# A change to a kernel

A Trainium2 kernel in raw Bass. Each change is traced through the code before it is run; then its result is given, and at the end why.

## The inputs

From the reference program:

~~~python
D_MODEL = 2048
BATCH = 1
SEQ = 256
DEPTH = 1
DEC_BATCH = 8
DEC_SEQ = 4
PAST_LEN = 2048
PAGE_SIZE = 128
A_HEADS = 8
A_DK = 128
A_DV = 128
A_KEY_WIDTH = A_HEADS * A_DK
A_WIDTH = A_HEADS * A_DV
HGRN_CHUNK = 64
B_HEADS = 16
B_KV_HEADS = 4
B_GROUP = B_HEADS // B_KV_HEADS
B_HD = 64
B_WIDTH = B_HEADS * B_HD
B_KV_WIDTH = B_KV_HEADS * B_HD
WINDOW = 128
ATTN_SCALE = 1.0 / math.sqrt(B_HD)
NEG_LOGIT = -1e30
LB_FLOOR = 1e-20
N_BUCKETS = 32
MAX_DISTANCE = 128
MIX_WIDTH = A_WIDTH + B_WIDTH
SPLIT_POINTS = (A_KEY_WIDTH,
                2 * A_KEY_WIDTH,
                2 * A_KEY_WIDTH + A_WIDTH,
                2 * A_KEY_WIDTH + 2 * A_WIDTH,
                2 * A_KEY_WIDTH + 2 * A_WIDTH + B_WIDTH,
                2 * A_KEY_WIDTH + 2 * A_WIDTH + B_WIDTH + B_KV_WIDTH)
IN_WIDTH = 2 * A_KEY_WIDTH + 2 * A_WIDTH + B_WIDTH + 2 * B_KV_WIDTH
D_FF = ((8 * D_MODEL // 3 + 255) // 256) * 256
RMS_EPS = 1e-6
_drawn_inputs = setup_inputs
def setup_inputs(seed: int = 0) -> dict:
    key = jax.random.key(seed)
    ks = jax.random.split(key, 20)
    w = min(WINDOW, PAST_LEN)
    def nrm(k, shape, scale):
        return scale * jax.random.normal(k, shape, jnp.float32)
    return {
        'x_prompt': nrm(ks[0], (BATCH, SEQ, D_MODEL), 1.0),
        'x_sample': nrm(ks[1], (DEC_BATCH, DEC_SEQ, D_MODEL), 1.0),
        'cache_k': nrm(ks[2], (DEPTH, DEC_BATCH, w, B_KV_HEADS, B_HD), 1.0),
        'cache_v': nrm(ks[3], (DEPTH, DEC_BATCH, w, B_KV_HEADS, B_HD), 1.0),
        'state_hgrn': nrm(ks[4], (DEPTH, DEC_BATCH, A_HEADS, A_DK, A_DV), 0.5),
        'norm_mix': 1.0 + nrm(ks[5], (DEPTH, D_MODEL), 0.02),
        'w_in': nrm(ks[6], (DEPTH, D_MODEL, IN_WIDTH), D_MODEL ** -0.5),
        'lower_bounds': 1.0 + nrm(ks[7], (DEPTH, A_KEY_WIDTH), 0.1),
        'hgrn_norm': 1.0 + nrm(ks[8], (DEPTH, A_DV), 0.02),
        'q_norm': 1.0 + nrm(ks[9], (DEPTH, B_HD), 0.02),
        'k_norm': 1.0 + nrm(ks[10], (DEPTH, B_HD), 0.02),
        'attn_sinks': nrm(ks[11], (DEPTH, B_HEADS), 0.5),
        'rel_bias_table': nrm(ks[12], (N_BUCKETS, B_HEADS), 0.5),
        'w_out': nrm(ks[13], (DEPTH, MIX_WIDTH, D_MODEL), MIX_WIDTH ** -0.5),
        'norm_ffn': 1.0 + nrm(ks[14], (DEPTH, D_MODEL), 0.02),
        'w_gate': nrm(ks[15], (DEPTH, D_MODEL, D_FF), D_MODEL ** -0.5),
        'w_up': nrm(ks[16], (DEPTH, D_MODEL, D_FF), D_MODEL ** -0.5),
        'w_down': nrm(ks[17], (DEPTH, D_FF, D_MODEL), D_FF ** -0.5),
    }
def setup_inputs(seed=0):
    import zlib
    import numpy as np
    out = dict(_drawn_inputs(seed))
    spreads = {}
    factors = {'hgrn_norm': 6.212, 'q_norm': 26.227, 'attn_sinks': 82.73, 'norm_ffn': 4.018}
    for name, (base, spread) in spreads.items():
        noise = np.random.default_rng([zlib.crc32(name.encode()), seed]).standard_normal(out[name].shape)
        drawn = base * np.exp(spread * noise) if base else spread * noise
        out[name] = __import__('jax').numpy.asarray(drawn.astype(out[name].dtype))
    for name, factor in factors.items():
        out[name] = (out[name] * factor).astype(out[name].dtype)
    return out
~~~

## The kernel

This version passes the check below. Parts that the changes do not touch are left out, as marked.

~~~python
import math
from contextlib import ExitStack
import numpy as np
import concourse.bass as bass
from concourse import mybir
F32 = mybir.dt.float32
F32R = mybir.dt.float32r
U8 = mybir.dt.uint8
ALU = mybir.AluOpType
ACT = mybir.ActivationFunctionType
AX = mybir.AxisListType
P = 128
# ... lines 13 to 17 left out
T = TP + TS
# ... lines 19 to 45 left out
S_AT = 14
# ... lines 47 to 52 left out
S_HN = 45
# ... lines 54 to 56 left out
KEYS_FIRST = [8, 9, 0, 1, 2, 3, 4, 5, 6, 7]
# ... lines 58 to 86 left out
def layer_kernel(nc, x_prompt, x_sample, cache_k, cache_v, state_hgrn, norm_mix, w_in, lower_bounds, hgrn_norm,
# ... lines 88 to 98 left out
    with ExitStack() as ctx:
        def sb(name, shape, dt=F32):
            return ctx.enter_context(nc.sbuf_tensor(name, shape, dt))
        def sem(name):
            return ctx.enter_context(nc.semaphore(name))
# ... lines 104 to 157 left out
        ms_q = reg_qkf[:, 0:8 * T]
        ms_k = reg_qkf[:, 14 * T:16 * T]
        ms_h = reg_qkf[:, 16 * T:24 * T]
# ... lines 161 to 215 left out
        rt_done = sem("rt_done")
# ... lines 217 to 224 left out
        qk_root = sem("qk_root")
        qk_normed = sem("qk_normed")
# ... lines 227 to 259 left out
        sp_copied = sem("sp_copied")
        so_done = sem("so_done")
        so_copied = sem("so_copied")
        lb_sub = sem("lb_sub")
        lb_exp = sem("lb_exp")
        f_sig = sem("f_sig")
        k_made = sem("k_made")
        q_sig = sem("q_sig")
        q_made = sem("q_made")
        i_copied = sem("i_copied")
        g_sig = sem("g_sig")
        g_made = sem("g_made")
        v_t = sem("v_t")
        v_tokd = sem("v_tokd")
        lv_done = sem("lv_done")
        lv_kept = sem("lv_kept")
        lv_next = sem("lv_next")
        at_zero = sem("at_zero")
        s0_in = [sem(f"s0_in{i}") for i in range(4)]
        kv_t = sem("kv_t")
        kv_copied = sem("kv_copied")
        v_owned = sem("v_owned")
        sm_o = sem("sm_o")
        sm_own = sem("sm_own")
        o_taken = sem("o_taken")
        own_taken = sem("own_taken")
        o_t = sem("o_t")
        sm_oc = sem("sm_oc")
        sm_st = sem("sm_st")
        s0_new = sem("s0_new")
        s0_out = [sem(f"s0_out{i}") for i in range(4)]
        po_done = sem("po_done")
        po_copied = sem("po_copied")
        ktp_done = sem("ktp_done")
        ktp_copied = sem("ktp_copied")
        ps_done = sem("ps_done")
        ps_copied = sem("ps_copied")
        ps_out = sem("ps_out")
# ... lines 298 to 303 stand in the diff
        hl_done = sem("hl_done")
        x_added = sem("x_added")
        sq2_done = sem("sq2_done")
        ssq2_done = sem("ssq2_done")
        xgh_done = sem("xgh_done")
        xgl_done = sem("xgl_done")
        rstd2_done = sem("rstd2_done")
        gate_scaled = sem("gate_scaled")
        gate_silu = sem("gate_silu")
        gate_ready = sem("gate_ready")
        inner_done = sem("inner_done")
        innerh_done = sem("innerh_done")
        innerl_done = sem("innerl_done")
        down_added = sem("down_added")
        yt_done = sem("yt_done")
        yt_copied_a = sem("yt_copied_a")
        yt_copied_v = sem("yt_copied_v")
        y_out = sem("y_out")
        outs = sem("outs")
        n_outs = [0]
        def out_dma(eng, dst, src):
            eng.dma_start(dst, src).then_inc(outs, 16)
            n_outs[0] += 1
        block = ctx.enter_context(nc.Block())
        def units_through(s):
            return s + 1 if s < S_O else U_O + 2 * (s - S_O + 1)
        def units_ffn(c, i, down):
            if down:
                return U_FFN + 8 * (min(c + 2, NCH)) \
                    + 16 * c + 4 * (i + 1)
            if c < 2:
                return U_FFN + 8 * c + i + 1
            return U_FFN + 8 * c + 16 * (c - 1) + i + 1
        def gu_slab(c):
            return S_FFN + 8 * c + 4 * max(c - 1, 0)
        def dn_slab(c):
            return S_FFN + 8 * min(c + 2, NCH) + 4 * c
        def ffn_walk(gate_up, down):
# ... lines 342 to 504 left out
        def _(act):
            seq = [0]
            def link(ins):
                seq[0] += 1
                ins.then_inc(act_seq, 1)
                act.wait_ge(act_seq, seq[0])
# ... lines 511 to 532 left out
                    nc.scalar.activation(xT[:, k, :], x_slot[k % 6], ACT.Copy).then_inc(xt_copied_a, 1)
            def root(n, rows):
                act.wait_ge(ms_done, n)
                nc.scalar.activation(rows, rows, ACT.Sqrt).then_inc(rt_done, 1)
            def lower_bound():
                act.wait_ge(lb_sub, 1)
                nc.scalar.activation(lbs[:, 2, :], lbs[:, 1, :], ACT.Exp).then_inc(lb_exp, 1)
            def evacuate(s):
                if s < S_F:
                    if s < 10:
                        act.wait_ge(qkv_done, s + 1)
                        if s >= 2:
                            act.wait_ge(qk_ssq, s - 1)
                        src = reg_g[:, s, :] if s < 8 else kvT[:, s - 8, :]
                        nc.scalar.activation(tmp[:, s % 2, :], src, ACT.Square).then_inc(qk_sq, 1)
                elif s < S_Q:
                    h = s - S_F
                    act.wait_ge(z_made, h + 1)
                    nc.scalar.activation(k_a[:, h, :], f_a[:, h, :], ACT.Sigmoid, scale=-1.0)
                    nc.scalar.activation(f_a[:, h, :], f_a[:, h, :], ACT.Sigmoid).then_inc(f_sig, 1)
                elif s < S_I:
                    h = s - S_Q
                    act.wait_ge(z_made, AH + h + 1)
                    if h >= 2:
                        act.wait_ge(q_made, h - 1)
                    nc.scalar.activation(sig[:, h % 2, :], q_a[:, h, :], ACT.Sigmoid).then_inc(q_sig, 1)
                elif s < S_G:
                    h = s - S_I
                    if h == 0:
                        act.wait_ge(so_done, 1)
                    if h >= 2:
                        act.wait_ge(v_t, h - 1)
                    act.wait_ge(is_made, h + 1)
                    nc.scalar.activation(iT[:, h % 2, 0:TP], acc[bank_in(s)][:, 0:TP], ACT.Copy).then_inc(i_copied, 1)
                elif s < S_O:
                    h = s - S_G
                    act.wait_ge(z_made, 2 * AH + h + 1)
                    if h >= 2:
# ... lines 571 to 577 stand in the diff
                        nc.scalar.activation(k_both[HD * half:HD * half + HD, k, :], src, ACT.Copy)\
                            .then_inc(k_copied, 1)
            def token_major():
                act.wait_ge(vk_t, 1)
                nc.scalar.activation(v_tok[:, 0:2, :], mx[:, 0, :].rearrange("p (j c) -> p j c", j=2), ACT.Copy)\
                    .then_inc(vk_tok, 1)
                act.wait_ge(vk_t, 2)
                act.wait_ge(spilled, 16)
                nc.scalar.activation(k_tok[:, 0, :], mx[:, 2, 0:256], ACT.Copy)
                nc.scalar.activation(v_tok[0:TS, 2, :], mx[0:TS, 1, 0:256], ACT.Copy).then_inc(vk_tok, 1)
                nc.scalar.activation(k_tok[0:TS, 1, :], mx[0:TS, 1, 256:512], ACT.Copy).then_inc(vk_tok, 1)
            def exps(n):
                j = n % 2
                cols = slice(0, 2 * WIN) if j else slice(WIN, 2 * WIN)
                act.wait_ge(sc_max, n + 1)
                nc.scalar.activation(st[:, n % 2, 2, :], st[:, n % 2, 2, :], ACT.Exp)
                for h in range(G):
                    sc = scores[:, n % 2, h, cols]
                    ins = nc.scalar.activation(sc, sc, ACT.Exp, bias=st[:, n % 2, 1, h:h + 1],
                                               accum_out=st[:, n % 2, 3, h:h + 1])
                ins.then_inc(sc_exp, 1)
            def probs_copy(n):
                j = n % 2
                act.wait_ge(pt_done, n + 1)
                if n >= 1:
                    act.wait_ge(pv_done, n)
                for blk in range(1 - j, 2):
                    ins = nc.scalar.activation(probs_t[:, blk], mx[:, 2 + blk, :].rearrange("p (h t) -> p h t", h=G),
                                               ACT.Copy)
                ins.then_inc(pt_copied, 1)
            def out_high(n):
                k, j = divmod(n, 2)
                act.wait_ge(pv_done, n + 1)
# ... lines 611 to 616 stand in the diff
                        src = reg_g[HD * (g % 2):HD * (g % 2) + HD, 2 * k + g // 2, TP:T]
                        dst = q_rows[HD * (k % 2):HD * (k % 2) + HD, k, :, LB * g:LB * g + LB]
                        nc.scalar.activation(dst, src.rearrange("p (b l) -> p b l", b=NB), ACT.Copy)\
                            .then_inc(qr_done, 1)
                act.wait_ge(sc_biased, 2 * KVH)
                for n in range(2):
                    nc.scalar.activation(kT_cache[:, n, :, WIN:NK], kvT[:, 0:2, TP:T], ACT.Copy).then_inc(kn_copied, 1)
            def s_exps():
                act.wait_ge(ss_max, 1)
                nc.scalar.activation(s_st[:, 2, :], s_st[:, 2, :], ACT.Exp)
                for b in range(NB):
                    ins = nc.scalar.activation(s_scores[:, b, :], s_scores[:, b, :], ACT.Exp,
                                               bias=s_st[:, 1, b:b + 1], accum_out=s_st[:, 3, b:b + 1])
                ins.then_inc(ss_exp, 1)
            def s_probs_copy(n):
                act.wait_ge(sp_t, n + 1)
                nc.scalar.activation(s_probs_t[:, 4 * n:4 * n + 4, :],
                                     mx[:, 2 * n, :].rearrange("p (b m) -> p b m", b=4), ACT.Copy)
                nc.scalar.activation(s_new_t[:, 4 * n:4 * n + 4, :],
                                     mx[0:TS, 2 * n + 1, :].rearrange("p (b m) -> p b m", b=4), ACT.Copy)\
                    .then_inc(sp_copied, 1)
            def s_out_copy():
                act.wait_ge(so_done, 1)
                src = mx[0:HD, 0, :].rearrange("p (k b m) -> p k b m", k=KVH, b=NB)
                dst = s_out.rearrange("p (k m) (b l) -> p k m b l", k=KVH, b=NB)
                for g in range(G):
                    ins = nc.scalar.activation(dst[HD * (g % 2):HD * (g % 2) + HD, :, g // 2],
                                               src[:, :, :, LB * g:LB * g + LB], ACT.Copy)
                ins.then_inc(so_copied, 1)
                act.wait_ge(so_copied, 1)
                nc.scalar.activation(mix_h[:, :, TP:T], s_out, ACT.Copy).then_inc(so_copied, 1)
            def v_copy(h):
                if h == 0:
                    act.wait_ge(outs, 16 * TOKEN_OUTS)
                act.wait_ge(v_t, h + 1)
                for j in range(2):
                    ins = nc.scalar.activation(v_a[:, j, P * h:P * h + P], sp_bank[0][:, P * j:P * j + P], ACT.Copy,
# ... lines 654 to 674 left out
            def h_squares(heads):
# ... lines 676 to 678 left out
                for h in heads:
# ... lines 680 to 682 left out
            def h_high(heads):
                act.wait_ge(unit_done, S_O)
                for h in heads:
                    act.wait_ge(h_gated, h + 1)
                    nc.scalar.activation(act_h[:, h, :], q_a[:, h, :], ACT.Copy).then_inc(hh_done, 1)
# ... lines 688 to 710 left out
            for s in range(S_FFN):
                if 0 <= s - S_AT < 8:
                    high(s - 1 + WH, units_through(s - 1))
                if 0 <= s - S_AT - 2 < 8:
                    out_high(s - S_AT - 2)
                if 0 <= s - S_AT < 8:
                    exps(s - S_AT)
                    evacuate(s - 1)
                if 0 <= s - S_AT - 1 < 8:
                    probs_copy(s - S_AT - 1)
                if s == S_LB:
                    lower_bound()
                if s == S_QKN - 2:
                    root(2, ms_q)
                if s == S_QKN - 1:
                    root(3, ms_k)
                if s == S_QKN:
                    k_halves()
                if s == S_QKN + 1:
                    token_major()
                if s == S_SA - 1:
                    q_to_rows()
                if s == S_SA + 2:
                    s_exps()
                if s == S_SA + 4:
                    s_probs_copy(0)
                    s_probs_copy(1)
                    s_out_copy()
                if 0 <= s - S_PO < 4:
                    prompt_out_copy(2 * (s - S_PO))
                    prompt_out_copy(2 * (s - S_PO) + 1)
                if 0 <= s - S_VT < AH:
                    v_copy(s - S_VT)
                if s in (S_SM + 4, S_SM + 8):
                    sampled_out_copy((s - S_SM) // 4 - 1)
                if s in (S_SM, S_SM + 4):
                    sampled_keys_copy((s - S_SM) // 4)
                if 0 <= s - S_PS < 4:
                    prompt_state_copies(s - S_PS)
                if s == S_HN:
                    h_squares(range(2, 6))
# ... lines 752 to 759 stand in the diff
                    evacuate(s)
                if s == S_HN - 1:
                    h_squares(range(0, 2))
                if s >= S_FFN - 4:
                    for m in (2 * (s - S_FFN + 4), 2 * (s - S_FFN + 4) + 1):
                        x2_high(m)
                if s < S_FFN - 1:
                    high(s + WH, units_through(s))
            for m in range(8, KD):
                x2_high(m)
            high(S_FFN - 1 + WH, U_FFN)
            root(5, rstd2)
            def gate_up(c):
                for i in range(GU):
                    t, up = divmod(i, 2)
                    n = c * FC + t
                    if not up:
                        act.wait_ge(gate_scaled, n + 1)
                        nc.scalar.activation(tmp[:, 2 + t % 2, :], tmp[:, t % 2, :], ACT.Silu).then_inc(gate_silu, 1)
                    else:
                        act.wait_ge(inner_done, n + 1)
                        nc.scalar.activation(mix_h[:, FC * (c % 2) + t, :], tmp[:, 4 + t % 2, :], ACT.Copy)\
                            .then_inc(innerh_done, 1)
                    ahead(gu_slab(c) + i, units_ffn(c, i, False))
            def ahead(s, units):
                if s + WH >= N_SLABS:
                    return
                high(s + WH, units)
            def down(c):
                for i in range(DN):
                    ahead(dn_slab(c) + i, units_ffn(c, i, True))
            def y_copies(q):
                act.wait_ge(yt_done, q + 1)
                for j in (0, 2):
                    rows = P if j < 2 else TS
                    nc.scalar.activation(xtok[0:rows, j, 512 * q:512 * q + 512], mx[0:rows, j, :], ACT.Copy)\
                        .then_inc(yt_copied_a, 1)
# ... lines 797 to 800 left out
        def _(dve):
            seq = [0]
            def link(ins):
                seq[0] += 1
                ins.then_inc(dve_seq, 1)
                dve.wait_ge(dve_seq, seq[0])
# ... lines 807 to 812 left out
            def mean_square(rows, ps, width, n):
                nc.vector.tensor_scalar(rows, ps, 1.0 / width, EPS, ALU.mult, ALU.add).then_inc(ms_done, 1)
                dve.wait_ge(rt_done, n)
            def norm1():
# ... lines 817 to 838 left out
                link(nc.vector.reciprocal(rs, rs))
# ... lines 840 to 845 left out
            def lower_bound():
                x, d, e, r = (lbs[:, n, :] for n in range(4))
                link(nc.vector.tensor_copy(r, x))
                nc.vector.tensor_tensor(d, x, r, ALU.subtract).then_inc(lb_sub, 1)
                dve.wait_ge(lb_exp, 1)
                link(nc.vector.reciprocal(r, e))
                link(nc.vector.tensor_tensor(e, e, r, ALU.mult))
                link(nc.vector.tensor_tensor(e, e, e, ALU.subtract))
                link(nc.vector.tensor_scalar(x, e, LB_FLOOR, None, ALU.max))
                link(nc.vector.tensor_scalar(d, e, -1.0, 1.0, ALU.mult, ALU.add))
# ... lines 856 to 858 left out
            def bias_of_rows():
                dve.wait_ge(lut_done, 2)
                nc.vector.tensor_copy(s_bias, mx[:, 2, 0:132])
                nc.vector.tensor_copy(head_g[:, 3:4], mx[:, 2, 132:133]).then_inc(lut_copied, 1)
                link(nc.vector.tensor_scalar(head_g[:, 0:1], head_g[:, 0:1], SCALE, None, ALU.mult))
            def evacuate(s):
                ps = acc[bank_in(s)][:, 0:T]
                dve.wait_ge(unit_done, s + 1)
                if S_I <= s < S_G:
                    nc.vector.tensor_tensor(i_s[:, s - S_I, :], ps[:, TP:T], rstd1[:, TP:T], ALU.mult)\
                        .then_inc(is_made, 1)
                    return
                if s < S_F:
                    dst = reg_g[:, s, :] if s < 8 else kvT[:, s - 8, :]
                elif s < S_Q:
                    dst = f_a[:, s - S_F, :]
                elif s < S_I:
                    dst = q_a[:, s - S_Q, :]
                else:
                    dst = reg_g[:, s - S_G, :]
                nc.vector.tensor_tensor(dst, ps, rstd1[:, :], ALU.mult).then_inc(qkv_done if s < S_F else z_made, 1)
            def finish(s):
                if S_F <= s < S_Q:
                    h = s - S_F
                    dve.wait_ge(f_sig, h + 1)
                    nc.vector.tensor_scalar(f_a[:, h, :], f_a[:, h, :], lbs[:, 1, h:h + 1], lbs[:, 0, h:h + 1],
                                            ALU.mult, ALU.add)
                    nc.vector.tensor_scalar(k_a[:, h, :], k_a[:, h, :], lbs[:, 1, h:h + 1], None, ALU.mult)\
                        .then_inc(k_made, 1)
                elif S_Q <= s < S_I:
                    h = s - S_Q
                    dve.wait_ge(q_sig, h + 1)
                    nc.vector.tensor_tensor(q_a[:, h, :], q_a[:, h, :], sig[:, h % 2, :], ALU.mult).then_inc(q_made, 1)
                elif S_G <= s < S_O:
                    h = s - S_G
                    dve.wait_ge(g_sig, h + 1)
                    nc.vector.tensor_tensor(reg_g[:, h, :], reg_g[:, h, :], sig[:, h % 2, :], ALU.mult)\
                        .then_inc(g_made, 1)
            def qk_mean(i):
                dst = ms_q[:, T * i:T * i + T] if i < 8 else ms_k[:, T * (i - 8):T * (i - 7)]
# ... lines 899 to 913 stand in the diff
                k, j = divmod(n, 2)
                cols = slice(0, 2 * WIN) if j else slice(WIN, 2 * WIN)
                width = 2 * WIN if j else WIN
                sc = scores[:, n % 2, :, cols]
                mneg, es = st[:, n % 2, 1, :], st[:, n % 2, 2, :]
                dve.wait_ge(sc_done, n + 1)
                dve.wait_ge(bias_in[k % 2], 64 * (k // 2 + 1))
                if n >= 2:
                    dve.wait_ge(pt_done, n - 1)
                ps = mx[:, 0:2, :].rearrange("p a (b s) -> p (a b) s", b=2)[:, :, 0:width]
                nc.vector.tensor_tensor(sc, ps, bias_buf[k % 2][:, :, cols], ALU.add).then_inc(sc_biased, 1)
                dve.wait_ge(sc_biased, n + 1)
                link(nc.vector.tensor_reduce(st[:, n % 2, 0, :], sc, AX.X, ALU.max))
                if n == 0:
                    dve.wait_ge(sinks_in, 16)
                sk = sinks[:, G * k:G * k + G].rearrange("p (gg par) -> p par gg", par=2)
                mx4 = st[:, n % 2, 0, :].rearrange("p (par gg) -> p par gg", par=2)
                link(nc.vector.tensor_tensor(mx4, mx4, sk, ALU.max))
                nc.vector.tensor_tensor(es.rearrange("p (par gg) -> p par gg", par=2), sk, mx4, ALU.subtract)
                nc.vector.tensor_scalar(mneg, st[:, n % 2, 0, :], -1.0, None, ALU.mult).then_inc(sc_max, 1)
            def softmax_back(n):
                dve.wait_ge(sc_exp, n + 1)
                link(nc.vector.tensor_tensor(st[:, n % 2, 3, :], st[:, n % 2, 3, :], st[:, n % 2, 2, :], ALU.add))
                nc.vector.reciprocal(st[:, n % 2, 4, :], st[:, n % 2, 3, :]).then_inc(sc_inv, 1)
            def out_low(n):
                k, j = divmod(n, 2)
                dve.wait_ge(mixh_done, n + 1)
                nc.vector.tensor_tensor(mix_l[:, 2 * k:2 * k + 2, P * j:P * j + P],
                                        mx[:, 2, 0:256].rearrange("p (m t) -> p m t", m=2),
                                        mix_h[:, 2 * k:2 * k + 2, P * j:P * j + P].bitcast(F32),
                                        ALU.subtract).then_inc(mixl_done, 1)
            def s_bias_place():
                dve.wait_ge(qr_zero, 2)
                for b in range(NB):
                    nc.vector.tensor_copy(s_bias_new[:, b, LB * b:LB * b + LB], s_bias[:, WIN:WIN + LB])\
                        .then_inc(sb_new, 1)
            def keys_copy(i):
# ... lines 951 to 968 left out
            def s_softmax_front():
                dve.wait_ge(ss_biased, 3)
                link(nc.vector.tensor_reduce(s_st[:, 0, :], s_scores, AX.X, ALU.max))
                link(nc.vector.tensor_scalar(s_st[:, 0, :], s_st[:, 0, :], head_g[:, 3:4], None, ALU.max))
# ... lines 973 to 975 left out
            def s_softmax_back():
                dve.wait_ge(ss_exp, 1)
                link(nc.vector.tensor_tensor(s_st[:, 3, :], s_st[:, 3, :], s_st[:, 2, :], ALU.add))
                link(nc.vector.reciprocal(s_st[:, 4, :], s_st[:, 3, :]))
# ... lines 980 to 1010 left out
            def level_up(lv):
# ... lines 1012 to 1027 left out
                link(nc.vector.tensor_tensor(k_l, k_l, fa, ALU.mult))
# ... lines 1029 to 1041 left out
                                        ALU.mult).then_inc(lv_next, 1)
            def sampled_take(u):
                g, p = divmod(u, 4)
                dve.wait_ge(sm_o, u + 1)
                for bb in range(2):
                    ps = sp_bank[1][:, P * bb:P * bb + P]
                    mine = own[:, 2 * p + bb:2 * p + bb + 1]
                    if p == 0 and bb == 0:
                        if g:
                            dve.wait_ge(o_t, g)
                        link(nc.vector.tensor_scalar(o_tok, ps, mine, None, ALU.mult))
                    else:
                        ins = nc.vector.scalar_tensor_tensor(out=o_tok, in0=ps, scalar=mine, in1=o_tok, op0=ALU.mult,
                                                             op1=ALU.add)
                        if bb == 0:
                            link(ins)
                ins.then_inc(o_taken, 1)
                dve.wait_ge(o_taken, u + 1)
                if p == 1:
                    dve.wait_ge(sm_own, g + 1)
                    nc.vector.tensor_tensor(o_tok, sp_bank[3][:, 0:P], o_tok, ALU.add).then_inc(own_taken, 1)
                    dve.wait_ge(own_taken, g + 1)
            def new_states(u):
                g, p = divmod(u, 4)
                dve.wait_ge(s0_in[u % 4], 32 * (u // 4 + 1))
                dve.wait_ge(sm_st, u + 1)
                for hh in range(HG):
                    for bb in range(2):
                        t = TP + LB * (2 * p + bb)
                        s = s0[:, u % 4, hh, bb, :]
                        ins = nc.vector.scalar_tensor_tensor(
                            out=s, in0=s, scalar=f_a[:, HG * g + hh, t:t + 1],
                            in1=sp_bank[hh][:, P * bb:P * bb + P], op0=ALU.mult, op1=ALU.add)
                    ins.then_inc(s0_new, 1)
            def h_mean(heads):
                for h in heads:
                    dve.wait_ge(h_ssq, h + 1)
                    if h == 0:
# ... lines 1080 to 1088 stand in the diff
                    nc.vector.tensor_tensor(q_a[:, h, :], q_a[:, h, :], reg_g[:, h, :], ALU.mult).then_inc(h_gated, 1)
                def lows(h):
                    dve.wait_ge(hh_done, h + 1)
# ... lines 1092 to 1097 stand in the diff
                    gate(h)
                for h in heads:
                    lows(h)
            def add_unit(u):
                m = u % 16
                if u == 0:
                    dve.wait_ge(reloaded, 16)
                if u >= 16:
                    dve.wait_ge(x_added, m + 1)
                dve.wait_ge(unit_done, U_O + u + 1)
                nc.vector.tensor_tensor(xT[:, m, :], acc[(U_O + u) % 4][:, 0:T], xT[:, m, :], ALU.add)\
                    .then_inc(x_added, 1)
            def x2_low(m):
                dve.wait_ge(xgh_done, m + 1)
                nc.vector.scalar_tensor_tensor(out=act_l[:, x2_place(m), :], in0=xT[:, m, :],
                                               scalar=gains[:, 1, m:m + 1],
                                               in1=act_h[:, x2_place(m), :].bitcast(F32),
                                               op0=ALU.mult, op1=ALU.subtract).then_inc(xgl_done, 1)
            norm1()
            for s in range(S_FFN):
                if 0 <= s - S_AT < 8:
                    softmax_front(s - S_AT)
                if 0 <= s - S_AT - 2 < 8:
                    out_low(s - S_AT - 2)
                if 0 <= s - S_AT < 8:
                    evacuate(s - 1)
                    low(s - 1 + WL, units_through(s - 1))
                    softmax_back(s - S_AT)
                    finish(s - 1)
                if s == S_LB:
                    lower_bound()
# ... lines 1129 to 1141 stand in the diff
                    bias_of_rows()
                if s == S_SA - 1:
                    s_bias_place()
                if S_SA <= s <= S_SA + 1:
                    keys_copy(2 * (s - S_SA))
                    keys_copy(2 * (s - S_SA) + 1)
                if s == S_SA + 1:
                    s_bias_add(0)
                if s == S_SA + 2:
                    s_bias_add(1)
                    s_bias_add(2)
                    s_softmax_front()
                    s_softmax_back()
                if s == S_SA + 4:
                    s_out_low()
                if 0 <= s - S_LV < 8:
                    level_merge(s - S_LV)
                if 0 <= s - S_SM - 1 < NU:
                    new_states(s - S_SM - 1)
                    finish(s - 1)
                if 0 <= s - S_LV < 8:
                    next_level(s - S_LV)
                if 0 <= s - S_SM - 1 < NU:
                    low(s - 1 + WL, units_through(s - 1))
                if s == S_LV + 8:
                    cross_copy()
                if 0 <= s - S_SM < NU:
                    sampled_take(s - S_SM)
                if s == S_HN + 1:
# ... lines 1171 to 1180 stand in the diff
                    evacuate(s)
                if S_O <= s:
                    for u in (2 * (s - S_O), 2 * (s - S_O) + 1):
                        add_unit(u)
                if s >= S_FFN - 4:
                    for m in (2 * (s - S_FFN + 4), 2 * (s - S_FFN + 4) + 1):
                        x2_low(m)
                if not (S_SM <= s < S_SM + NU or s == S_FFN - 1):
                    low(s + WL, units_through(s))
                    finish(s)
            for m in range(8, KD):
                x2_low(m)
            low(S_FFN - 1 + WL, U_FFN)
            dve.wait_ge(ssq2_done, 1)
            mean_square(rstd2, mx[:, 0, 0:T], D, 5)
            nc.vector.reciprocal(rstd2, rstd2).then_inc(rstd2_done, 1)
            dve.wait_ge(rstd2_done, 1)
            def gate_up(c):
                for i in range(GU):
                    t, up = divmod(i, 2)
                    n = c * FC + t
                    ps = acc[bank_gu(i)][:, 0:T]
                    dve.wait_ge(unit_done, units_ffn(c, i, False))
                    if not up:
                        if n >= 2:
                            dve.wait_ge(gate_silu, n - 1)
                        nc.vector.tensor_tensor(tmp[:, t % 2, :], ps, rstd2, ALU.mult).then_inc(gate_scaled, 1)
                        dve.wait_ge(gate_silu, n + 1)
                        nc.vector.tensor_tensor(tmp[:, 2 + t % 2, :], tmp[:, 2 + t % 2, :], rstd2, ALU.mult)\
                            .then_inc(gate_ready, 1)
                    else:
                        dve.wait_ge(gate_ready, n + 1)
                        if n >= 2:
                            dve.wait_ge(innerl_done, n - 1)
                        nc.vector.tensor_tensor(tmp[:, 4 + t % 2, :], ps, tmp[:, 2 + t % 2, :], ALU.mult)\
                            .then_inc(inner_done, 1)
                        dve.wait_ge(innerh_done, n + 1)
# ... lines 1218 to 1244 left out
        def _(pe):
# ... lines 1246 to 1282 left out
                for l in range(LB):
                    mm(mx[:, 2, 0:132], rows_of[:, P * l:P * l + P], by_dist[:, 127 - l:127 - l + 132],
                       start=(l == 0), stop=(l == LB - 1))
                for l in range(LB):
                    ins = mm(mx[:, 2, 132:133], rows_of[:, P * l:P * l + P], sink_col,
                             start=(l == 0), stop=(l == LB - 1))
                ins.then_inc(lut_done, 1)
            def passes(bank, s, k, cols, a_hi, a_lo, between, place=lambda i: i):
                w_h = wh[:, s % WH, :].rearrange("p (k c) -> p k c", k=k)
                w_l = wl[:, s % WL, :].rearrange("p (k c) -> p k c", k=k)
                out = acc[bank][:, 0:T]
                for i in range(k):
                    mm(out, w_h[:, i, cols], a_hi[:, place(i), :], start=(i == 0), stop=False)
                    mm(out, w_h[:, i, cols], a_lo[:, place(i), :], start=False, stop=False)
                between()
                for i in range(k):
                    ins = mm(out, w_l[:, i, cols], a_hi[:, place(i), :], start=False, stop=(i == k - 1))
                ins.then_inc(unit_done, 1)
            def passes_as_they_come(bank, s, high_sem, low_sem, between, place=lambda i: i):
                w_h = wh[:, s % WH, :].rearrange("p (k c) -> p k c", k=KD)
                w_l = wl[:, s % WL, :].rearrange("p (k c) -> p k c", k=KD)
                out = acc[bank][:, 0:T]
                for i in range(KD):
                    pe.wait_ge(high_sem, i + 1)
                    mm(out, w_h[:, i, :], act_h[:, place(i), :], start=(i == 0), stop=False)
                between()
                for i in range(KD):
                    mm(out, w_l[:, i, :], act_h[:, place(i), :], start=False, stop=False)
                for i in range(KD):
                    pe.wait_ge(low_sem, i + 1)
                    ins = mm(out, w_h[:, i, :], act_l[:, place(i), :], start=False, stop=(i == KD - 1))
                ins.then_inc(unit_done, 1)
            def qk_squares(i):
                pe.wait_ge(qk_sq, i + 1)
                if i >= 2:
                    pe.wait_ge(qk_kept, i - 1 if i < 9 else 7)
                if i == 9:
                    pe.wait_ge(ms_done, 2)
                mm(mx[:, i % 2, 0:T], pairs, tmp[:, i % 2, :], start=True, stop=True).then_inc(qk_ssq, 1)
            def token_major():
                pe.wait_ge(qkv_done, 12)
                pe.wait_ge(qk_normed, 10)
                for c in range(2):
                    for j in range(2):
                        ins = nc.tensor.transpose(mx[:, 0, 256 * j + P * c:256 * j + P * c + P],
                                                  kvT[:, 2 + c, P * j:P * j + P], ident)
                ins.then_inc(vk_t, 1)
                for c in range(2):
                    nc.tensor.transpose(mx[0:TS, 1, P * c:P * c + P], kvT[:, 2 + c, TP:T], ident)
                    nc.tensor.transpose(mx[0:TS, 1, 256 + P * c:256 + P * c + P], kvT[:, c, TP:T], ident)
                    ins = nc.tensor.transpose(mx[:, 2, P * c:P * c + P], kvT[:, c, P:TP], ident)
                ins.then_inc(vk_t, 1)
            def prompt_scores(n):
# ... lines 1336 to 1346 stand in the diff
                    ins = mm(mx[:, par, 256 * gg:256 * gg + width], reg_g[half, 2 * k + gg, P * j:P * j + P],
                             k_both[half, k, 0:width], start=True, stop=True)
                ins.then_inc(sc_done, 1)
            def probs_transpose(n):
                j = n % 2
                pe.wait_ge(sc_probs, n + 1)
                if n:
                    if n % 2:
                        pe.wait_ge(mixl_done, n)
                    pe.wait_ge(pt_copied, n)
                else:
                    pe.wait_ge(vk_tok, 3)
                for blk in range(1 - j, 2):
                    for h in range(G):
                        ins = nc.tensor.transpose(mx[:, 2 + blk, P * h:P * h + P],
                                                  scores[:, n % 2, h, P * blk:P * blk + P], ident)
                ins.then_inc(pt_done, 1)
            def prompt_out(n):
                k, j = divmod(n, 2)
                pe.wait_ge(pt_copied, n + 1)
                if n:
                    pe.wait_ge(mixl_done, n)
                for g in range(G):
                    par, gg = g % 2, g // 2
                    for blk in range(1 - j, 2):
                        ins = mm(mx[HD * par:HD * par + HD, 2, P * gg:P * gg + P],
                                 v_tok[:, j - 1 + blk, HD * k:HD * k + HD],
                                 probs_t[:, blk, 2 * par + gg, :], start=(blk == 1 - j), stop=(blk == 1))
                ins.then_inc(pv_done, 1)
            def sampled_scores(i):
                if i == 0:
                    pe.wait_ge(pt_copied, 2 * KVH)
                    pe.wait_ge(mixl_done, 2 * KVH)
                    pe.wait_ge(qr_done, 16)
                    pe.wait_ge(kn_copied, 2)
                else:
                    pe.wait_ge(kc_copied, i)
# ... lines 1384 to 1535 left out
            def h_squares(heads):
                pe.wait_ge(po_copied, AH)
                for h in heads:
# ... lines 1539 to 1547 left out
            def at_start(s):
# ... lines 1549 to 1554 left out
                if 0 <= s - S_AT < 8:
                    prompt_scores(s - S_AT)
                if 0 <= s - S_AT - 2 < 8:
                    prompt_out(s - S_AT - 2)
# ... lines 1559 to 1573 left out
                if s in (S_HN, S_HN + 1):
                    h_squares(range(4 * (s - S_HN), 4 * (s - S_HN) + 2))
            def in_the_middle(s):
# ... lines 1577 to 1580 left out
                if 0 <= s - S_AT - 1 < 8:
                    probs_transpose(s - S_AT - 1)
# ... lines 1583 to 1596 left out
                if s in (S_HN, S_HN + 1):
                    h_squares(range(4 * (s - S_HN) + 2, 4 * (s - S_HN) + 4))
# ... lines 1599 to 1618 left out
            for s in range(S_FFN):
                at_start(s)
                pe.wait_ge(high_done, s + 1)
                def low_parts(first):
                    if first:
# ... lines 1624 to 1647 left out
            def gate_up(c):
                for i in range(GU):
# ... lines 1650 to 1662 left out
                    first = c == 0 and i == 0
                    def between():
                        if first:
                            x2_ssq()
                        pe.wait_ge(low_done, s + 1)
                    if first:
# ... lines 1669 to 1723 left out
def kernel(**inputs):
# ... lines 1725 to 1734 left out
    for name, a in zip(("small", "masks", "bucket", "rows"), constants()):
        arrays[f"const_{name}_dram"] = a
        args.append(nc.dram_tensor(f"const_{name}_dram", a.shape, _mybir.dt.from_np(a.dtype), kind="ExternalInput").ap())
    for i, shape in enumerate(_OUTS):
# ... lines 1739 to 1742 left out
~~~

## The check

Each version is built for the chip and then run in the instruction-level simulator with its race detector on. The run must end, and the outputs must be finite and agree with the reference within bounds. A version can fail by a data race, a semaphore race, a deadlock, NaN or inf, wrong values, a read of memory that it has not written, or a refusal by the build. The simulator fills memory that was never written with NaN and refuses most reads of bytes that still belong to an earlier tile.

## Change 1, to the kernel above

~~~diff
--- before.py
+++ after.py
@@ -298,6 +298,7 @@
         h_sq = sem("h_sq")
         h_ssq = sem("h_ssq")
         h_kept = sem("h_kept")
+        h_inv = sem("h_inv")
         h_normed = sem("h_normed")
         h_gated = sem("h_gated")
         hh_done = sem("hh_done")
@@ -571,7 +572,7 @@
                         act.wait_ge(g_made, h - 1)
                     nc.scalar.activation(sig[:, h % 2, :], reg_g[:, h, :], ACT.Sigmoid).then_inc(g_sig, 1)
             def k_halves():
-                act.wait_ge(qk_normed, 10)
+                act.wait_ge(qk_normed, 4)
                 for k in range(KVH):
                     src = kvT[HD * (k % 2):HD * (k % 2) + HD, k // 2, :]
                     for half in range(2):
@@ -611,6 +612,7 @@
                 nc.scalar.activation(mix_h[:, 2 * k:2 * k + 2, P * j:P * j + P],
                                      mx[:, 2, 0:256].rearrange("p (m t) -> p m t", m=2), ACT.Copy).then_inc(mixh_done, 1)
             def q_to_rows():
+                act.wait_ge(qk_normed, 10)
                 act.wait_ge(qr_zero, 2)
                 for k in range(KVH):
                     for g in range(G):
@@ -752,8 +754,8 @@
                 if s == S_HN + 1:
                     h_squares(range(6, 8))
                     root(4, ms_h)
-                if s in (S_HN + 2, S_HN + 3):
-                    h_high(range(4 * (s - S_HN - 2), 4 * (s - S_HN - 1)))
+                if S_HN + 2 <= s < S_HN + 6:
+                    h_high(range(2 * (s - S_HN - 2), 2 * (s - S_HN - 1)))
                 if S_AT <= s + 1 < S_AT + 8:
                     continue
                 if s < S_O:
@@ -899,15 +901,15 @@
                 dve.wait_ge(qk_ssq, i + 1)
                 nc.vector.tensor_scalar(dst, mx[:, i % 2, 0:T], 1.0 / HD, EPS, ALU.mult, ALU.add)\
                     .then_inc(ms_done if i in (7, 9) else qk_kept, 1)
-            def qk_inverse(n, ms):
-                dve.wait_ge(rt_done, n)
-                nc.vector.reciprocal(ms, ms).then_inc(qk_root, 1)
-                dve.wait_ge(qk_root, n - 1)
-            def qk_norm(tiles):
-                for i in tiles:
+            def qk_norm(first, tiles):
+                invs = [ms_q[:, T * i:T * i + T] if i < 8 else ms_k[:, T * (i - 8):T * (i - 7)] for i in tiles]
+                dve.wait_ge(rt_done, 3 if tiles[0] >= 8 else 2)
+                for inv in invs:
+                    nc.vector.reciprocal(inv, inv).then_inc(qk_root, 1)
+                for n, (i, inv) in enumerate(zip(tiles, invs)):
+                    dve.wait_ge(qk_root, first + n + 1)
                     dst = reg_g[:, i, :] if i < 8 else kvT[:, i - 8, :]
                     g = head_g[:, 0:1] if i < 8 else head_g[:, 1:2]
-                    inv = ms_q[:, T * i:T * i + T] if i < 8 else ms_k[:, T * (i - 8):T * (i - 7)]
                     nc.vector.scalar_tensor_tensor(out=dst, in0=dst, scalar=g, in1=inv, op0=ALU.mult, op1=ALU.mult)\
                         .then_inc(qk_normed, 1)
             def softmax_front(n):
@@ -1080,9 +1082,10 @@
                         dve.wait_ge(ps_done, AH // 2)
                     nc.vector.tensor_scalar(ms_h[:, T * h:T * h + T], mx[:, h % 4, 0:T], 1.0 / P, EPS, ALU.mult,
                                             ALU.add).then_inc(ms_done if h == AH - 1 else h_kept, 1)
-            def h_inverse():
+            def h_inverse(heads):
                 dve.wait_ge(rt_done, 4)
-                link(nc.vector.reciprocal(ms_h, ms_h))
+                for h in heads:
+                    nc.vector.reciprocal(ms_h[:, T * h:T * h + T], ms_h[:, T * h:T * h + T]).then_inc(h_inv, 1)
             def h_out(heads):
                 def gate(h):
                     dve.wait_ge(h_normed, h + 1)
@@ -1092,6 +1095,7 @@
                     nc.vector.tensor_tensor(act_l[:, h, :], q_a[:, h, :], act_h[:, h, :].bitcast(F32),
                                             ALU.subtract).then_inc(hl_done, 1)
                 for h in heads:
+                    dve.wait_ge(h_inv, h + 1)
                     nc.vector.scalar_tensor_tensor(out=q_a[:, h, :], in0=q_a[:, h, :], scalar=head_g[:, 2:3],
                                                    in1=ms_h[:, T * h:T * h + T], op0=ALU.mult, op1=ALU.mult)\
                         .then_inc(h_normed, 1)
@@ -1129,13 +1133,12 @@
                 if 3 <= s <= 11:
                     qk_mean(s - 3)
                 if s == S_QKN - 1:
-                    qk_inverse(2, ms_q)
-                    qk_norm(range(0, 4))
+                    qk_norm(0, (0, 1))
                     qk_mean(9)
                 if s == S_QKN:
-                    qk_inverse(3, ms_k)
-                    qk_norm(KEYS_FIRST[:2])
-                    qk_norm(range(4, 8))
+                    qk_norm(2, (8, 9))
+                if s in (S_AT - 1, S_AT + 1, S_AT + 3):
+                    qk_norm(s - S_AT + 5, (s - S_AT + 3, s - S_AT + 4))
                 if s == S_LUT:
                     bias_by_distance()
                 if s == S_LUT + 1:
@@ -1171,10 +1174,9 @@
                     h_mean(range(4, AH))
                 if s == S_HN:
                     h_mean(range(4))
-                if s == S_HN + 2:
-                    h_inverse()
-                if s in (S_HN + 2, S_HN + 3):
-                    h_out(range(4 * (s - S_HN - 2), 4 * (s - S_HN - 1)))
+                if S_HN + 2 <= s < S_HN + 6:
+                    h_inverse(range(2 * (s - S_HN - 2), 2 * (s - S_HN - 1)))
+                    h_out(range(2 * (s - S_HN - 2), 2 * (s - S_HN - 1)))
                 if S_AT <= s + 1 < S_AT + 8:
                     continue
                 if s < S_O:
@@ -1336,11 +1338,11 @@
                 k, j = divmod(n, 2)
                 width = 2 * WIN if j else WIN
                 if n == 0:
-                    pe.wait_ge(qk_normed, 10)
                     pe.wait_ge(k_copied, 8)
                     pe.wait_ge(vk_tok, 3)
                 else:
                     pe.wait_ge(sc_biased, n)
+                pe.wait_ge(qk_normed, 4 + 2 * k)
                 for g in range(G):
                     par, gg = g % 2, g // 2
                     half = slice(HD * par, HD * par + HD)
~~~

### Trace

1. The hunks in order.
- Adds the semaphore `h_inv`.
- ACT `k_halves` waits for `qk_normed` 4 instead of 10.
- ACT `q_to_rows` gains a wait for `qk_normed` 10.
- ACT `h_high` runs in four pairs of heads at S_HN+2 to S_HN+5, where it ran in two groups of four.
- DVE `qk_inverse` goes. `qk_norm(first, tiles)` takes the reciprocals per tile in `ms_q`/`ms_k`, counted on `qk_root`.
- DVE `h_inverse(heads)` inverts slices of `ms_h`, counted on `h_inv`. `h_out` waits for `h_inv`.
- The DVE main loop moves the `qk_norm` calls: tiles (0,1), (8,9), then (2,3), (4,5), (6,7) at s = S_AT-1, S_AT+1, S_AT+3, which is 13, 15, 17.
- DVE runs `h_inverse`/`h_out` by pairs.
- PE `prompt_scores` waits for `qk_normed` 4 + 2k on every n, where n = 0 alone waited for 10.

2. `h_inv`: only DVE increments it, once per head in order, so heads 0 to 7 give values 1 to 8. `h_out` has `dve.wait_ge(h_inv, h + 1)` before it reads `ms_h[:, T * h:T * h + T]`. The Trainium skill's Vector engine page says that queue order alone does not make a same-engine read-after-write safe. This wait supplies the completion order that `link` supplied before.

3. The `qk_root` count: does each multiply wait for its own reciprocal? The call with first = 0 makes increments 1 and 2 and waits for 1, then 2. The call with first = 2 waits for 3 and 4. At s = 13, `s - S_AT + 5` is 4 with tiles (2,3), giving 5 and 6. At s = 15 it is 6 with tiles (4,5), and at s = 17 it is 8 with tiles (6,7), ending at 10. Each target counts exactly the reciprocals up to the tile's own, all from one engine.

4. The roots: `dve.wait_ge(rt_done, 3 if tiles[0] >= 8 else 2)` gives 2 for the q tiles and 3 for tiles (8,9). Root 3 needs `ms_done` 3, which `qk_mean(9)` raises. DVE issues that at S_QKN-1, after `qk_norm(0, (0, 1))` and before `qk_norm(2, (8, 9))`. The later q calls ask for 2, already met. No cycle here.

5. Values of `qk_normed`: after (0,1) it is 2, after (8,9) it is 4, after (2,3) 6, after (4,5) 8, after (6,7) 10. `k_halves` reads only `kvT` tiles 0 and 1, which are tiles 8 and 9, so 4 covers them. `prompt_scores` reads `reg_g[half, 2 * k + gg, ...]`: k = 0 uses tiles 0, 1 at value 4; k = 1 uses 2, 3 at 6; k = 3 uses 6, 7 at 10. The data coverage agrees.

6. Who else waits on `qk_normed`? PE `token_major` is printed whole and no hunk touches it:
`pe.wait_ge(qkv_done, 12)` and `pe.wait_ge(qk_normed, 10)`.
Before the change all ten norms were issued by DVE at S_QKN or earlier. Now 10 is reached only by the call at s = 17. Can DVE get there without `token_major`?

7. DVE at s = 14 begins with `softmax_front(0)`, ahead of any norm in that iteration. It executes `dve.wait_ge(sc_done, n + 1)`, that is `sc_done` 1. All calls up to s = 13 leave `qk_normed` at 6 at most. Tiles (4,5) and (6,7) come later in DVE program order, at s = 15 and 17.

8. `sc_done` 1 comes from PE `prompt_scores(0)`, which for n = 0 still has `pe.wait_ge(vk_tok, 3)`. The three increments of `vk_tok` are in ACT `token_major`: one after `act.wait_ge(vk_t, 1)`, two after `act.wait_ge(vk_t, 2)`. Both `vk_t` increments are in PE `token_major`, behind its wait for `qk_normed` 10.

9. The PE call site of `token_major` is left out; does that matter? If it stands before `prompt_scores(0)`, PE blocks in it at `qk_normed` 6. If it stood after, PE would block at `vk_tok` 3 instead. In either place `sc_done` stays 0. The cycle is DVE (`sc_done` 1) on PE scores, on ACT copies (`vk_tok` 3), on PE transposes (`vk_t`), on `qk_normed` 10, on DVE at s = 17. Every member is an unconditional wait, so it occurs on every schedule.

10. The remaining places. `q_to_rows` waits for 10 before reading `reg_g`, so its moved read is ordered. The `ms_q` slices now live until s = 17; whether another view shares those bytes then lies in left-out lines. Buffer views cannot lift the cycle of step 9.

11. The four-pair gate: at S_HN+2, DVE inverts heads 0, 1, multiplies, and gates them; ACT `h_high` waits for `h_gated` 1 and 2; DVE `lows` waits for `hh_done` 1 and 2. The pairs match on both engines through heads 6, 7 at S_HN+5. No new cycle appears in the printed part.

12. Weighing: the norm and gate counts are consistent, but `token_major` on PE keeps the old total of 10 while the norms that complete it are now placed behind the first softmax. The forecast is a deadlock around s = 14, before any value could come out wrong. Nothing else found comes earlier or is as certain.

Verdict before the run: it deadlocks (chance of passing: 3 in 100).

### Result

The version deadlocked.

~~~text
DeadlockException: Deadlock detected!
simulate(): machine quiescent with 26 timeline(s) still parked — deadlock:
  core 0 I-2176: parked on SemWait { wait: SyncWait { sync_type: semaphore, id: 155, ant_name: Some("sc_done"), wait_mode: sem_ge_imm, wait_value: Some(1), wait_reg: None }, receive_overhead_ns: 11 }
  core 0 I-495: parked on SemWait { wait: SyncWait { sync_type: semaphore, id: 158, ant_name: Some("sc_exp"), wait_mode: sem_ge_imm, wait_value: Some(1), wait_reg: None }, receive_overhead_ns: 8 }
  core 0 I-5281: parked on SemWait { wait: SyncWait { sync_type: semaphore, id: 145, ant_name: Some("qk_normed"), wait_mode: sem_ge_imm, wait_value: Some(10), wait_reg: None }, receive_overhead_ns: 29 }
  core 0 I-879: parked on SemWait { wait: SyncWait { sync_type: semaphore, id: 147, ant_name: Some("vk_t"), wait_mode: sem_ge_imm, wait_value: Some(1), wait_reg: None }, receive_overhead_ns: 8 }
[cut]
~~~

## Trying a fix

Steps 6 to 9 found it: the message's `qk_normed` 10, `vk_t` 1 and `sc_done` 1 are the waits of PE `token_major`, ACT `token_major` and `softmax_front(0)`. The transposes need `kvT` tiles 0 and 1 normed, so the repair waits for 4, as `k_halves` does.

~~~diff
--- before.py
+++ after.py
@@ -1324,5 +1324,5 @@
             def token_major():
                 pe.wait_ge(qkv_done, 12)
-                pe.wait_ge(qk_normed, 10)
+                pe.wait_ge(qk_normed, 4)
                 for c in range(2):
                     for j in range(2):
~~~

DVE raises 4 at S_QKN, before any `sc_done` wait, so the cycle opens. Count 4 also follows `qk_mean(8)` and `qk_mean(9)`, whose banks the transposes overwrite. Later scores need 6, 8 and 10, issued at s = 13, 15 and 17, before their softmax fronts. The remaining risk is in left-out lines: another use of the `ms_q` bytes before s = 17, or an order that the old total of 10 gave silently. A pass is likely. Chance of passing: 85 in 100.

The patched version passed the check.

The run confirms that `qk_normed` 4 is enough for `token_major` and that the cycle is gone; the patched version was not run on a chip. The patch cures the fault and gives up nothing of the change. That DVE raises 4 "before any `sc_done` wait" rests on S_QKN, whose value is left out; the pass and the arguments 0, 2, 4 support it. The four-pair gate ran as part of the whole and was not tested alone.

## Why change 1 failed

The deciding rule is that a wait's target must be reachable without anything that stands behind the wait, directly or through other engines. Before the change all ten norms were issued by S_QKN, ahead of the softmax, so the old total of 10 was reached without `token_major`.

A chip would hang too: the hang page of the Trainium skill names unsatisfiable semaphore waits as a cause.

The trace in hindsight. The forecast was right, and steps 6 to 9 decided it.

Step 7's "at most" 6 holds wherever S_QKN lies, since of the calls for norms the ones for (4,5) and (6,7) come at s = 15 and 17. Step 9's exact `qk_normed` 6 rests on S_QKN coming before 14, which is left out; the arguments 0, 2, 4 support it. Step 9 named the left-out call site of `token_major` and showed that either order blocks.

Step 10 calls the read in `q_to_rows` moved. The diff does not move it: it adds a wait in front of it, and the norms of the later tiles are what moved. Step 10 left open whether another view shares the `ms_q` bytes until s = 17. The patched version passes, so the simulator's race detector found no conflict there; the code for that is not printed.

To carry over. When increments of a counting semaphore are moved later in an engine's program, list every wait on that semaphore, including those in functions the change does not touch, and check that each old total is still reached before the engine that makes the increments waits, directly or through other engines, on that waiter's results.
